# A change to a kernel

A Trainium2 kernel in raw Bass. Each change is traced through the code before it is run; then its result is given, and at the end why.

## The inputs

From the reference program:

~~~python
D_MODEL = 1024
BATCH = 1
SEQ = 256
DEPTH = 1
DEC_BATCH = 1
DEC_SEQ = 64
PAST_LEN = 128
CHUNK = 64
A_HEADS = 8
A_DK = 128
A_DV = 128
D_A = A_HEADS * A_DK
D_B = D_MODEL // 2
CONV_K = 31
N_EXPERTS = 16
N_GROUPS = 4
EXP_PER_GROUP = N_EXPERTS // N_GROUPS
TOP_K = 2
D_FF = D_MODEL
MASK_SCORE = -1.0e4
N_IN = 4 * D_A + 2 * D_B + 2 * D_MODEL
SPLITS = [D_A, 2 * D_A, 3 * D_A, 4 * D_A, 4 * D_A + D_B, 4 * D_A + 2 * D_B,
          4 * D_A + 2 * D_B + D_MODEL]
DN_ALPHA = (2 * DEPTH) ** 0.25
DN_BETA = (8 * DEPTH) ** -0.25
LN_EPS = 1e-5
kernel_name = "hgrn2_conformer_gated_moe_stream_step"
_drawn_inputs = setup_inputs
def setup_inputs(seed: int = 0) -> dict:
    key = jax.random.key(seed)
    ks = jax.random.split(key, 32)
    n = lambda i, s: jax.random.normal(ks[i], s, jnp.float32)
    return {
        "x_prompt": n(0, (BATCH, SEQ, D_MODEL)),
        "x_sample": n(1, (DEC_BATCH, DEC_SEQ, D_MODEL)),
        "state_hgrn": 0.3 * n(2, (DEPTH, DEC_BATCH, A_HEADS, A_DK, A_DV)),
        "state_conv": 0.5 * n(3, (DEPTH, DEC_BATCH, CONV_K - 1, D_B)),
        "ln_in_g": 1.0 + 0.05 * n(4, (D_MODEL,)),
        "ln_in_b": 0.05 * n(5, (D_MODEL,)),
        "w_in": n(6, (DEPTH, D_MODEL, N_IN)) * D_MODEL ** -0.5,
        "lb_logits": 0.5 * n(7, (DEPTH, D_A)),
        "hg_norm_g": 1.0 + 0.05 * n(8, (DEPTH, A_DV)),
        "w_o_a": n(9, (DEPTH, D_A, D_MODEL)) * (D_A ** -0.5 * DN_BETA),
        "conv_w": n(10, (DEPTH, CONV_K, D_B)) * CONV_K ** -0.5,
        "conv_b": 0.02 * n(11, (DEPTH, D_B)),
        "cn_g": 1.0 + 0.05 * n(12, (DEPTH, D_B)),
        "cn_b": 0.05 * n(13, (DEPTH, D_B)),
        "w_o_b": n(14, (DEPTH, D_B, D_MODEL)) * (D_B ** -0.5 * DN_BETA),
        "w_out": n(15, (DEPTH, D_MODEL, D_MODEL)) * (D_MODEL ** -0.5 * DN_BETA),
        "ln1_g": 1.0 + 0.05 * n(16, (DEPTH, D_MODEL)),
        "ln1_b": 0.05 * n(17, (DEPTH, D_MODEL)),
        "w_router": n(18, (D_MODEL, N_EXPERTS)) * D_MODEL ** -0.5,
        "router_bias": 0.01 * n(19, (N_EXPERTS,)),
        "w_gate_e": n(20, (DEPTH, N_EXPERTS, D_MODEL, D_FF)) * D_MODEL ** -0.5,
        "w_up_e": n(21, (DEPTH, N_EXPERTS, D_MODEL, D_FF)) * D_MODEL ** -0.5,
        "w_down_e": n(22, (DEPTH, N_EXPERTS, D_FF, D_MODEL)) * (D_FF ** -0.5 * DN_BETA),
        "ln2_g": 1.0 + 0.05 * n(23, (DEPTH, D_MODEL)),
        "ln2_b": 0.05 * n(24, (DEPTH, D_MODEL)),
    }
def setup_inputs(seed=0):
    import zlib
    import numpy as np
    out = dict(_drawn_inputs(seed))
    spreads = {}
    factors = {'state_hgrn': 6.875, 'hg_norm_g': 4.051, 'conv_b': 4.279, 'cn_g': 4.054, 'cn_b': 3.331}
    for name, (base, spread) in spreads.items():
        noise = np.random.default_rng([zlib.crc32(name.encode()), seed]).standard_normal(out[name].shape)
        drawn = base * np.exp(spread * noise) if base else spread * noise
        out[name] = __import__('jax').numpy.asarray(drawn.astype(out[name].dtype))
    for name, factor in factors.items():
        out[name] = (out[name] * factor).astype(out[name].dtype)
    return out
~~~

## The kernel

This version passes the check below. Parts that the changes do not touch are left out, as marked.

~~~python
from contextlib import ExitStack
import concourse.bass as bass
from concourse import mybir
F32 = mybir.dt.float32
BF16 = mybir.dt.bfloat16
I32 = mybir.dt.int32
ALU = mybir.AluOpType
ACT = mybir.ActivationFunctionType
AX_X = mybir.AxisListType.X
P = 128
D = 1024
KT = D // P
SEQ, DEC = 256, 64
T = SEQ + DEC
HEADS = 8
DB = 512
CT = DB // P
TAPS = 31
HALO = TAPS - 1
UW = HALO + SEQ + HALO + DEC
CW = UW - HALO
NE = 16
GR = 4
CAP = 64
PAIRS = NE // 2
ROUNDS = T // CAP
RING = 4
EPS = 1e-5
ALPHA = 2.0 ** 0.25
QSCALE = float(P) ** -0.5
MASK_SCORE = -1.0e4
TILES = [(0, 128), (128, 128), (256, 64)]
# ... lines 33 to 35 left out
COFF = {"ident": 0, "reset": 128, "tri": 128 + T, "i64": 256 + T, "i16": 320 + T, "i4": 336 + T}
CWID = 340 + T
Q0, F0, V0, G0, UA0, UB0, GA0, GB0 = 0, D, 2 * D, 3 * D, 4 * D, 4 * D + DB, 5 * D, 6 * D
# ... lines 39 to 43 left out
    for t0, _ in TILES:
# ... lines 45 to 55 left out
class Chain:
    def __init__(self, eng, sem, per=0):
        self.eng, self.sem, self.per, self.base, self.n = eng, sem, per, 0, 0
    def turn(self, i):
        self.base, self.n = (i * self.per if self.per else 0), 0
    def __call__(self, ins):
        self.n += 1
        ins.then_inc(self.sem, 1)
        self.eng.wait_ge(self.sem, self.base + self.n)
    def end(self):
        assert self.n == self.per, (self.n, self.per)
def signal(eng, ins, sem, value):
    ins.then_inc(sem, 1)
    eng.wait_ge(sem, value)
def build(nc, a, o):
    with ExitStack() as ctx:
        def sb(name, shape, dt=F32):
            return ctx.enter_context(nc.sbuf_tensor(name, shape, dt))
        def sem(name):
            return ctx.enter_context(nc.semaphore(name))
        ring = sb("ring", [P, RING, 2, 4, D])
        slots = ring[:, RING - 1].rearrange("p b k n -> p b (k n)")
        cst = sb("cst", [P, CWID])
        ones_t = sb("ones", [P, P])
        ones = ones_t[:, :]
# ... lines 81 to 90 left out
        stats = sb("stats", [P, 3, 2, 6])
        mv = sb("mv", [P, 3, 2])
        rstd3 = sb("rstd3", [P, 3])
# ... lines 94 to 96 left out
        ar = sb("ar", [P, AR])
        ps = ctx.enter_context(nc.psum_tensor("ps", [P, 8, 512], F32))
# ... lines 99 to 107 left out
        tri = cst[:, COFF["tri"]:COFF["tri"] + P]
        i64 = cst[:, COFF["i64"]:COFF["i64"] + CAP]
        i16 = cst[:, COFF["i16"]:COFF["i16"] + NE]
        i4 = cst[:, COFF["i4"]:COFF["i4"] + GR]
        x0f, gb0, rows_a, hrows_a, maskf = carve(0, 3 * D, 2 * D, DB, P, 8 * P)
        x0 = x0f.rearrange("p (t n) -> p t n", t=3)
        gb0 = gb0.rearrange("p (g n) -> p g n", g=2)
# ... lines 115 to 123 left out
        X = [ring[:, 0, b].rearrange("p k n -> p (k n)")[:, 0:XW] for b in range(2)]
        mTf, sgbf, sgtf, t12f, cnf, csq = carve(0, KT * T, KT * T, 2 * T, 2 * T, CT * T, CT * CW)
        gb1f, ncv = carve(7680, 2 * D, 2 * DB)
        crs = acc
        mT = mTf.rearrange("p (k n) -> p k n", k=KT)
        sgb = sgbf.rearrange("p (k n) -> p k n", k=KT)
        sgt = sgtf.rearrange("p (b n) -> p b n", b=2)
        t12 = t12f.rearrange("p (b n) -> p b n", b=2)
        cn = cnf.rearrange("p (c n) -> p c n", c=CT)
        csq = csq.rearrange("p (c n) -> p c n", c=CT)
        ncv = ncv.rearrange("p (s n) -> p s n", s=2)
        gb1 = gb1f.rearrange("p (g n) -> p g n", g=2)
        x1 = mid[:, 0:3 * D].rearrange("p (t n) -> p t n", t=3)
        g2 = mid[:, 3 * D:4 * D]
        x1T = xT
        b2, yaccf, wrt, rb, L16, S16, Z16, M16, N16, O1, O2, GT16, PS6, G3, G4, rt, cur, cnt, cnti, eXT, ehs, eh, ehT, eos, ePm, eGm, eGT = carve(
            0, D, 3 * D, KT * NE, NE, *[48] * 8, 72, 24, 24, 144, 18, 20, 4, KT * P, D, D, KT * P, D, 384, 384, 384)
        yacc = yaccf.rearrange("p (t n) -> p t n", t=3)
        eXT, ehT = (v.rearrange("p (k n) -> p k n", k=KT) for v in (eXT, ehT))
        ePm, eGm, eGT = (v.rearrange("p (t n) -> p t n", t=3) for v in (ePm, eGm, eGT))
        wrt = wrt.rearrange("p (k n) -> p k n", k=KT)
# ... lines 145 to 148 left out
        rt = rt.rearrange("p (w t n) -> p w t n", w=3, t=3)
        cur = cur.rearrange("p (w t e) -> p w t e", w=3, t=3)
        flag = cnti[:, 0:1].bitcast(I32)
        const_in, mask_in, rows_in, hrows_in, gb0_in = (sem(n) for n in ("const_in", "mask_in", "rows_in", "hrows_in", "gb0_in"))
        x_in = [sem(f"x_in{t}") for t in range(3)]
# ... lines 154 to 162 stand in the diff
        names = ("f_done q_done g_done v_done e_ready ls_ready w_ready k_ready b_ready dr_ready dl_ready kexp_ready E_ready q_sb gc_ready gx_ready sg_ready "
                 "eb_ready kde_ready xr_ready xl_ready a_done am_ready as_ready qeb_ready kdec_ready kT_done kT_sb s_done sa_sb o_done "
                 "osq_ready rms_done rstd_ready rstd_exp o_out so_ready so_stored hc_dve hp_dve hc_act hp_act hc_pool hp_pool ho_dve v_sb round")
        h = {n: sem(n) for n in names.split()}
        tailT_done, tail_sb, tail_stored = sem("tailT_done"), sem("tail_sb"), sem("tail_stored")
        cmean_done, cdiff_ready, csq_ready, cvar_done, crs_ready, cz_ready, cn_ready = (
# ... lines 169 to 182 stand in the diff
        w_in, w_oa, w_ob, w_out = a["w_in"][0], a["w_o_a"][0], a["w_o_b"][0], a["w_out"][0]
        w_in_k = w_in.rearrange("(k p) n -> p k n", p=P)
# ... lines 185 to 195 stand in the diff
        def bcast(v, n):
            return v.rearrange("(o n) -> o n", o=1).to_broadcast([P, n])
        @block.sync
        def _(sp):
            sp.dma_start(x0[:, 0, :], xp[0]).then_inc(x_in[0], 16)
            sp.dma_start(x0[:, 1, :], xp[1]).then_inc(x_in[1], 16)
            sp.dma_start(x0[0:DEC, 2, :], xs).then_inc(x_in[2], 16)
            sp.dma_start(cst[:, :], a["consts"]).then_inc(const_in, 16)
            sp.dma_start(gb0[:, 0, :], bcast(a["ln_in_g"], D)).then_inc(gb0_in, 16)
            sp.dma_start(gb0[:, 1, :], bcast(a["ln_in_b"], D)).then_inc(gb0_in, 16)
            sp.dma_start(rows_a[0:TAPS, :], a["conv_w"][0]).then_inc(rows_in, 16)
            sp.dma_start(rows_a[31:32, :], a["conv_b"]).then_inc(rows_in, 16)
            sp.dma_start(rows_a[32:33, :], a["cn_g"]).then_inc(rows_in, 16)
            sp.dma_start(rows_a[33:34, :], a["cn_b"]).then_inc(rows_in, 16)
            sp.dma_start(rows_a[34:64, :], a["state_conv"][0, 0]).then_inc(rows_in, 16)
            sp.dma_start(hrows_a[0:8, :], a["lb_logits"].rearrange("o (h n) -> (o h) n", h=8)).then_inc(hrows_in, 16)
            sp.dma_start(hrows_a[8:9, :], a["hg_norm_g"]).then_inc(hrows_in, 16)
# ... lines 213 to 222 stand in the diff
                    sp.dma_start(sh[:, b, s], cols(first, c)).then_inc(wh_in[b], 16)
            def load_state(i, b):
                sp.dma_start(hSst[:, b, :], a["state_hgrn"][0, 0, bass.ds(2 * i + b, 1)].rearrange("o p n -> (o p) n")).then_inc(st_in[b], 16)
            def load_tail(i, b):
                c = 2 * i + b
                sp.dma_start(stl[:, b, 0:8], cols(GA0, c)).then_inc(wt_in[b], 16)
                sp.dma_start(stl[:, b, 8:16], cols(GB0, c)).then_inc(wt_in[b], 16)
                sp.dma_start(stl[:, b, 16:24], w_oa_k[:, :, bass.ds(c * P, P)]).then_inc(wt_in[b], 16)
            for b in range(2):
                load_head(0, b)
# ... lines 233 to 238 stand in the diff
                    load_head(i, b)
                    sp.wait_ge(h["so_ready"], 2 * i + b - 1)
                    sp.wait_ge(h["o_done"], 2 * i + b - 1)
# ... lines 242 to 275 stand in the diff
            with sp.Fori(1, PAIRS // 2) as i:
                for g in range(12):
                    sp.wait_ge(e["group_used"], 12 * i + g - RING + 1)
                    load_group(i, g)
            sp.wait_ge(routed, 1)
            more = sp.value_load(flag[0:1, :], min_val=0, max_val=1)
            with sp.If(more != 0):
                with sp.Fori(1, ROUNDS) as r:
                    with sp.Fori(0, PAIRS // 2) as i:
                        for g in range(12):
                            sp.wait_ge(e["group_used"], 6 * PAIRS * r + 12 * i + g - RING + 1)
                            load_group(i, g)
        @block.tensor
        def _(pe):
            def mm(out, lhsT, rhs, start, stop):
                return pe.matmul(out, lhsT, rhs, start=start, stop=stop)
# ... lines 292 to 295 left out
            for c in range(CT):
                pe.transpose(ps[:, 7, c * 64:c * 64 + 64], rows_a[0:64, c * P:c * P + P], ident[0:64, 0:64])
            pe.transpose(ps[:, 7, 256:265], hrows_a[0:9, :], ident[0:9, 0:9]).then_inc(rowsT_done, 1)
            def to_features(src, ready, done, copied, banks):
                for t, (_, n) in enumerate(TILES):
                    pe.wait_ge(ready, t + 1)
                    for hf in range(2):
                        bank = banks[2 * t + hf]
                        if bank in banks[:2 * t + hf]:
                            pe.wait_ge(copied, banks.index(bank) + 1)
                        for k in range(4):
                            last = pe.transpose(ps[:, bank, k * P:k * P + n], src[0:n, t, (4 * hf + k) * P:(4 * hf + k + 1) * P], ident[0:n, 0:n])
                        last.then_inc(done, 1)
            to_features(x0, x0_ready, x0T_done, x0T_sb, X0_BANKS)
            def project(bank, w):
                for k in range(KT):
                    last = mm(ps[:, bank, 0:T], w[:, k, :], xT[:, k, :], k == 0, k == KT - 1)
                return last
            pe.wait_ge(x0T_sb, 6)
            def cur_f(i, b, first):
# ... lines 316 to 318 left out
                project(0, sh[:, b, 0]).then_inc(h["f_done"], 1)
            def cur_q(i, b, first, after_rms):
# ... lines 321 to 324 left out
                project(1, sh[:, b, 1]).then_inc(h["q_done"], 1)
            def cur_g(i, b, first):
                if not first:
                    pe.wait_ge(h["sg_ready"], 2 * i + b)
                project(2, sh[:, b, 2]).then_inc(h["g_done"], 1)
            def cur_v(i, b, first):
                if not first:
                    pe.wait_ge(h["v_sb"], 2 * i + b)
                for t, (t0, n) in enumerate(TILES):
                    for k in range(KT):
                        last = mm(ps[0:n, 3, t * P:t * P + P], xT[:, k, t0:t0 + n], sh[:, b, 3, k, :], k == 0, k == KT - 1)
                last.then_inc(h["v_done"], 1)
            def levels(i, b, t, first):
                t0, n = TILES[t]
# ... lines 339 to 343 left out
                for lv in range(8):
# ... lines 345 to 352 left out
                    last = mm(ps[0:n, 4 + lv // 4, (lv % 4) * P:(lv % 4) * P + n], lo, ro, True, True)
                last.then_inc(h["a_done"], 1)
            def prev_kT(i, b, first):
# ... lines 356 to 358 left out
                for t, (t0, n) in enumerate(TILES):
                    last = pe.transpose(ps[0:n, 7, t * P:t * P + P], hkde[:, t0:t0 + n], ident)
                last.then_inc(h["kT_done"], 1)
            def prev_states(i, b):
# ... lines 363 to 365 left out
                for t, (t0, n) in enumerate(TILES):
                    last = mm(ps[:, 7, t * P:t * P + P], hkT[0:n, t, :], hV[0:n, t, :], True, True)
                last.then_inc(h["s_done"], 1)
            def prev_out(i, b, first):
# ... lines 370 to 379 left out
                mm(ps[:, 6, 256:320], hSst[:, b, :], hqeb[:, 256:320], True, False)
                pe.wait_ge(h["as_ready"], 3 * n1 + 3)
                mm(ps[:, 6, 256:320], hV[0:64, 2, :], hAS[0:64, 2, 0:64], False, True).then_inc(h["o_done"], 1)
            def rms(i, b):
# ... lines 384 to 386 left out
                mm(ps[:, 1, 0:T], ones, hosq, True, True).then_inc(h["rms_done"], 1)
# ... lines 388 to 408 left out
            last_rms = False
            head_turn((0, 0), None, None, first=True)
            head_turn((0, 1), (0, 0), None, first_prev=True)
            with pe.Fori(1, 4) as i:
# ... lines 413 to 423 stand in the diff
            prev_kT(3, 1, False)
            levels(3, 1, 2, False)
            prev_states(3, 1)
            pe.wait_ge(h["rstd_ready"], 7)
# ... lines 428 to 434 left out
            mm(ps[:, 4, 0:T], ones, hosq, True, True).then_inc(h["rms_done"], 1)
# ... lines 436 to 439 left out
            def tail(i, b, first):
# ... lines 441 to 443 left out
                for s, src in enumerate((xT, xT, oT)):
                    if first and s == 2 and b == 0:
                        pe.wait_ge(u_ready, 4)
                    for k in range(KT):
                        last = mm(ps[:, 3 * b + s, 0:T], stl[:, b, 8 * s + k, :], src[:, k, :], k == 0, k == KT - 1)
                last.then_inc(t_done, 1)
# ... lines 450 to 455 left out
            for c in range(CT):
                last = mm(ps[:, 6, 0:CW], ones, cT[:, c, :], c == 0, c == CT - 1)
            last.then_inc(cmean_done, 1)
            tail(3, 0, False)
            pe.wait_ge(csq_ready, 1)
            for c in range(CT):
                last = mm(ps[:, 7, 0:CW], ones, csq[:, c, :], c == 0, c == CT - 1)
            last.then_inc(cvar_done, 1)
            tail(3, 1, False)
            pe.wait_ge(crs_ready, 1)
            for s in range(2):
                for c in range(CT):
                    last = pe.transpose(ps[0:HALO, 6 + s, c * P:c * P + P], utail[:, c, s, :], ident)
# ... lines 469 to 491 stand in the diff
                    if b == 1:
                        last.then_inc(mix_done, 1)
            to_features(x1, x1_ready, x1T_done, x1T_sb, X1_BANKS)
            pe.wait_ge(x1T_sb, 6)
            pe.wait_ge(wrt_in, 16)
            for t, (t0, n) in enumerate(TILES):
                for k in range(KT):
                    last = mm(ps[0:n, 4, t * NE:t * NE + NE], x1T[:, k, t0:t0 + n], wrt[:, k, :], k == 0, k == KT - 1)
            last.then_inc(logit_done, 1)
# ... lines 501 to 507 stand in the diff
            def both(bank, lhs, g):
                for kk in range(4):
                    k = 4 * (g % 2) + kk
                    for hf in range(2):
                        for m in range(2):
                            last = mm(ps[64 * m:64 * m + 64, bank + hf, :], lhs[:, k, 64 * m:64 * m + 64], ring[:, g % RING, m, kk, hf * 512:hf * 512 + 512],
                                      k == 0, k == KT - 1)
                return last
            def group(g, i):
                pe.wait_ge(group_in[g % RING], 32 * (12 // RING) * i + 32 * (g // RING) + 32)
            def expert_pair(i, b, first):
                n = 2 * i + b
                pe.wait_ge(e["pick_ready"], n + 1)
                if not first:
                    pe.wait_ge(e["y_added"], 6 * n)
                for k in range(KT):
# ... lines 524 to 529 stand in the diff
                pe.wait_ge(e["eXT_a"], n + 1)
                pe.wait_ge(e["eXT_b"], n + 1)
                for g in range(6 * b, 6 * b + 4):
                    group(g, i)
                    both(0 if g < 6 * b + 2 else 2, eXT, g).then_inc(e["group_used"], 1)
                pe.wait_ge(e["eh_ready"], n + 1)
                for k in range(KT):
                    last = pe.transpose(ps[:, 4 + k // 4, (k % 4) * P:(k % 4) * P + P], eh[:, k * P:k * P + P], ident)
                last.then_inc(e["ehT_done"], 1)
                pe.wait_ge(e["ehT_a"], n + 1)
                pe.wait_ge(e["ehT_b"], n + 1)
                pe.wait_ge(e["eGT_sb"], n + 1)
                for g in range(6 * b + 4, 6 * b + 6):
                    group(g, i)
                    both(6, ehT, g).then_inc(e["group_used"], 1)
                pe.wait_ge(e["eos_ready"], n + 1)
                for t, (_, c) in enumerate(TILES):
                    for hf in range(2):
                        j = 2 * t + hf
                        if j >= 4:
                            pe.wait_ge(e["y_added"], 6 * n + j - 3)
                        mm(ps[0:c, 2 + j % 4, :], eGT[:, t, 0:c], eos[:, hf * 512:hf * 512 + 512], True, True).then_inc(e["y_done"], 1)
# ... lines 552 to 563 left out
        def _(act):
            step = Chain(act, act_step)
# ... lines 566 to 573 left out
            def copy_features(dst, done, copied, banks):
                for t, (t0, n) in enumerate(TILES):
                    for hf in range(2):
                        act.wait_ge(done, 2 * t + hf + 1)
                        src = ps[:, banks[2 * t + hf], :].rearrange("p (k n) -> p k n", k=4)[:, :, 0:n]
# ... lines 579 to 625 left out
            def tile_exp(i, b, first):
# ... lines 627 to 631 left out
                for t, (t0, c) in enumerate(TILES):
                    last = act.activation(hkde[:, t0:t0 + c], hb[:, t0:t0 + c], ACT.Exp, scale=-1.0, bias=hb[:, t0 + c - 1:t0 + c])
# ... lines 634 to 697 left out
            def conv_gate(i, b):
                n = 2 * i + b
                act.wait_ge(u_done, n + 1)
# ... lines 701 to 709 left out
            def tail(i, b, first=False):
                n = 2 * i + b
                act.wait_ge(t_done, n + 1)
# ... lines 713 to 715 left out
                dst = sgb[:, bass.ds(n, 1), :].rearrange("p o n -> p (o n)")
                signal(act, act.activation(dst, ps[:, 3 * b + 1, 0:T], ACT.Sigmoid), sgt_ready, 2 * n + 2)
# ... lines 718 to 726 left out
            act.wait_ge(cvar_done, 1)
            step(act.activation(crs, ps[:, 7, 0:CW], ACT.Ln, bias=eps1[:, :], scale=1.0 / DB))
            signal(act, act.activation(crs, crs, ACT.Exp, scale=-0.5), crs_ready, 1)
            act.wait_ge(cz_ready, 1)
            for c in range(CT):
                for s, (dst, src) in enumerate(((slice(0, SEQ), slice(0, SEQ)), (slice(SEQ, T), slice(SEQ + HALO, CW)))):
                    signal(act, act.activation(cn[:, c, dst], cT[:, c, src], ACT.Silu, scale=vt[:, c, 32:33], bias=vt[:, c, 33:34]), cn_ready, 2 * c + s + 1)
            tail(3, 1)
            act.wait_ge(tailT_done, 1)
            for s in range(2):
# ... lines 737 to 751 stand in the diff
                act.wait_ge(e["eGT_done"], n + 1)
                signal(act, act.activation(eGT[:, :, :].rearrange("p t n -> p (t n)")[:, 0:T], ps[:, 6, 0:T], ACT.Copy), e["eGT_sb"], n + 1)
                act.wait_ge(e["group_used"], 6 * n + 2)
                signal(act, act.activation(ehs, ps[:, 0:2, :].rearrange("p b n -> p (b n)"), ACT.Silu), e["silu_ready"], n + 1)
                act.wait_ge(e["ehT_done"], n + 1)
                signal(act, act.activation(ehT[:, 0:4, :], ps[:, 4, :].rearrange("p (k n) -> p k n", k=4), ACT.Copy), e["ehT_a"], n + 1)
                act.wait_ge(e["group_used"], 6 * n + 6)
                signal(act, act.activation(eos, ps[:, 6:8, :].rearrange("p b n -> p (b n)"), ACT.Copy), e["eos_ready"], n + 1)
# ... lines 760 to 766 left out
            rstd_of(var2, rstd2, step)
            act.wait_ge(tail_stored, 32)
            act.wait_ge(h["so_stored"], 256)
            for t, (t0, c) in enumerate(TILES):
                act.wait_ge(y_ready, t + 1)
                dst = o["y_prompt"][0, t0:t0 + c] if t < 2 else o["y_sample"][0]
                act.dma_start(dst, yacc[0:c, t, :]).then_inc(y_stored, 16)
            act.wait_ge(y_stored, 48)
        @block.gpsimd
        def _(pool):
            cc = Chain(pool, h["hc_pool"], 12)
            pc = Chain(pool, h["hp_pool"], 6)
            def key_decay(i, b):
# ... lines 780 to 782 left out
                for lv, hs in enumerate(LV):
# ... lines 784 to 786 left out
                    ins = pool.tensor_tensor(xv, bv[:, :, hs - 1:hs].to_broadcast([P, w // (2 * hs), hs]), bv[:, :, 0:hs], ALU.subtract)
# ... lines 788 to 790 left out
            def key_side(i, b):
# ... lines 792 to 794 left out
                for lv, hs in enumerate(LV):
# ... lines 796 to 798 left out
                    ins = pool.tensor_tensor(xv, xv, kv, ALU.mult)
# ... lines 800 to 803 left out
            def level_sums(i, b, tiles, first):
# ... lines 805 to 807 left out
                for t in tiles:
# ... lines 809 to 815 left out
                    pc(pool.tensor_tensor(am[:, lo:lo + left, 0:w], am[:, lo:lo + left, 0:w], am[:, lo + 4:lo + 4 + left, 0:w], ALU.add))
                    rest = 2
                    pc(pool.tensor_tensor(am[:, lo:lo + rest, 0:w], am[:, lo:lo + rest, 0:w], am[:, lo + 2:lo + 2 + rest, 0:w], ALU.add))
                    signal(pool, pool.tensor_tensor(hAS[0:w, t, 0:w], am[:, lo, 0:w], am[:, lo + 1, 0:w], ALU.add), h["as_ready"], 3 * n + t + 1)
# ... lines 820 to 839 left out
        def _(dve):
            step = Chain(dve, dve_step)
            step(dve.memset(one1[:, :], 1.0))
            step(dve.memset(eps1[:, :], EPS))
            step(dve.memset(mv[:, :, :], 1.0))
            step(dve.memset(ones, 1.0))
            signal(dve, dve.memset(uc[:, :, 0:HALO], 0.0), setup_done, 1)
# ... lines 847 to 856 stand in the diff
                ins = dve.bn_aggr(mv[0:n, t, :], stats[0:n, t, :, :].rearrange("p s n -> p (s n)"))
# ... lines 858 to 865 stand in the diff
            step(dve.tensor_copy(vt[:, :, :].rearrange("p c n -> p (c n)"), ps[:, 7, 0:256]))
            step(dve.tensor_copy(hv[:, :], ps[:, 7, 256:265]))
            step(dve.tensor_tensor(lb[:, :], hv[:, 0:8], hv[:, 0:8], ALU.subtract))
            signal(dve, dve.tensor_scalar(olb[:, :], lb[:, :], -1.0, 1.0, ALU.mult, ALU.add), params_ready, 1)
            dve.wait_ge(x0T_done, 6)
            cc = Chain(dve, h["hc_dve"], 15)
            pc = Chain(dve, h["hp_dve"], 1)
            def forget_in(i, b, first):
# ... lines 874 to 876 left out
                cc(dve.scalar_tensor_tensor(hls, ps[:, 0, 0:T], 0.0, he, ALU.min, ALU.subtract))
                if not first:
                    dve.wait_ge(h["a_done"], 3 * n - 3)
                signal(dve, dve.tensor_tensor(hk[:, b, :], hls, ps[:, 0, 0:T], ALU.subtract), h["ls_ready"], n + 1)
                cc(dve.tensor_tensor(hls, hls, hw, ALU.add))
# ... lines 882 to 884 left out
                signal(dve, dve.tensor_tensor_scan(hb, reset, hls, 0.0, ALU.mult, ALU.add), h["b_ready"], n + 1)
            def level_decay(i, b):
                n = 2 * i + b
                for lv, hs in enumerate(LV):
# ... lines 889 to 891 left out
                    ins = dve.tensor_tensor(xv[:, :, hs:2 * hs], bv[:, :, hs:2 * hs], bv[:, :, hs - 1:hs].to_broadcast([P, w // (2 * hs), hs]), ALU.subtract)
                    if lv < 6:
                        cc(ins)
                signal(dve, ins, h["dr_ready"], n + 1)
# ... lines 896 to 907 left out
            def query_side(i, b):
# ... lines 909 to 911 left out
                for lv, hs in enumerate(LV):
# ... lines 913 to 915 left out
                    ins = dve.tensor_tensor(xv, xv, qv, ALU.mult)
# ... lines 917 to 1021 left out
            step(dve.tensor_scalar(crs, ps[:, 6, 0:CW], 1.0 / DB, None, ALU.mult))
            for c in range(CT):
                ins = dve.tensor_tensor(cT[:, c, :], cT[:, c, :], crs, ALU.subtract)
                if c < CT - 1:
                    step(ins)
            signal(dve, ins, cdiff_ready, 1)
            tail(3, 0)
            dve.wait_ge(crs_ready, 1)
            for c in range(CT):
                ins = dve.tensor_tensor(cT[:, c, :], cT[:, c, :], crs, ALU.mult)
                if c < CT - 1:
                    step(ins)
            signal(dve, ins, cz_ready, 1)
            tail(3, 1)
            step(dve.tensor_scalar(alI, ident, ALPHA, None, ALU.mult))
            bc = Chain(dve, mb_step)
            for d in range(KT):
                dve.wait_ge(yb_done, d + 1)
                bc(dve.tensor_tensor(t12[:, d % 2, :], ps[:, (1, 2, 4, 5)[d % 4], 0:T], sgb[:, d, :], ALU.mult))
                signal(dve, dve.tensor_tensor(mT[:, d, :], mT[:, d, :], t12[:, d % 2, :], ALU.add), mb_ready, d + 1)
            def stats1(t, n):
                dve.wait_ge(mix_done, t + 1)
# ... lines 1044 to 1060 stand in the diff
                rs(dve.tensor_copy(L16[0:n, t, :], ps[0:n, 4, t * NE:t * NE + NE]))
            mx = cnt[:, 0:3]
            w3 = [P, 3, NE]
            def b3(v):
                return v.rearrange("p (t o) -> p t o", o=1).to_broadcast(w3)
            def bi(v):
                return v.rearrange("p (o n) -> p o n", o=1).to_broadcast(w3)
            rs(dve.tensor_reduce(mx, L16, AX_X, ALU.max))
            signal(dve, dve.tensor_tensor(L16, L16, b3(mx), ALU.subtract), lmax_ready, 1)
            dve.wait_ge(lexp_ready, 1)
            rs(dve.tensor_reduce(mx, L16, AX_X, ALU.add))
            rs(dve.reciprocal(mx, mx))
            rs(dve.tensor_tensor(S16, L16, b3(mx), ALU.mult))
            dve.wait_ge(rb_in, 16)
            rs(dve.tensor_tensor(Z16, S16, bi(rb), ALU.add))
            zg = Z16.rearrange("p t (g s) -> p (t g) s", g=GR)
            rs(dve.tensor_tensor(PS6[:, :, 0:3], zg[:, :, 0:3], zg[:, :, 1:4], ALU.add))
            rs(dve.tensor_tensor(PS6[:, :, 3:5], zg[:, :, 0:2], zg[:, :, 2:4], ALU.add))
            rs(dve.tensor_tensor(PS6[:, :, 5:6], zg[:, :, 0:1], zg[:, :, 3:4], ALU.add))
            gsc, gone = G3[:, 0:3, :], G3[:, 3:6, :]
            rs(dve.tensor_reduce(gsc.rearrange("p t g -> p (t g)"), PS6, AX_X, ALU.max))
            def first_best(score, one, idx, n, work):
# ... lines 1083 to 1085 left out
                rs(dve.tensor_reduce(mx, score, AX_X, ALU.max))
                rs(dve.tensor_tensor(one, score, bb(mx), ALU.is_equal))
                rs(dve.tensor_scalar(work, one, -1.0e3, 1.0e3, ALU.mult, ALU.add))
                rs(dve.tensor_tensor(work, work, ib, ALU.add))
                rs(dve.tensor_reduce(mx, work, AX_X, ALU.min))
                rs(dve.tensor_tensor(one, work, bb(mx), ALU.is_equal))
            first_best(gsc, gone, i4, GR, G4[:, 0:3, :])
            def by_group(v):
                return v.rearrange("p t (g o) -> p (t g) o", o=1).to_broadcast([P, 3 * GR, NE // GR])
            mg = M16.rearrange("p t (g s) -> p (t g) s", g=GR)
            rs(dve.tensor_tensor(mg, zg, by_group(gone), ALU.mult))
            rs(dve.tensor_scalar(G4[:, 0:3, :], gone, -MASK_SCORE, MASK_SCORE, ALU.mult, ALU.add))
            rs(dve.tensor_tensor(mg, mg, by_group(G4[:, 0:3, :]), ALU.add))
            first_best(M16, O1, i16, NE, N16)
            rs(dve.scalar_tensor_tensor(M16, O1, -1.0e9, M16, ALU.mult, ALU.add))
            first_best(M16, O2, i16, NE, N16)
            rs(dve.tensor_tensor(O1, O1, O2, ALU.add))
            rs(dve.tensor_tensor(GT16, O1, S16, ALU.mult))
            rs(dve.tensor_reduce(mx, GT16, AX_X, ALU.add))
            rs(dve.reciprocal(mx, mx))
            rs(dve.tensor_tensor(rt[:, 2], GT16, b3(mx), ALU.mult))
            rs(dve.memset(O1[64:128, 2, :], 0.0))
            rs(dve.memset(rt[64:128, 2, 2, :], 0.0))
            signal(dve, dve.tensor_copy(rt[:, 1], O1), chosen, 1)
            dve.wait_ge(pos_done, 1)
            rs(dve.tensor_copy(rt[:, 0], ps[:, 5, 0:3 * NE].rearrange("p (t n) -> p t n", t=3)))
# ... lines 1112 to 1130 stand in the diff
                dve.wait_ge(e["eXT_done"], n + 1)
                signal(dve, dve.tensor_copy(eXT[:, 4:8, :], ps[:, 5, :].rearrange("p (k n) -> p k n", k=4)), e["eXT_b"], n + 1)
                dve.wait_ge(e["group_used"], 6 * n + 4)
                dve.wait_ge(e["silu_ready"], n + 1)
                signal(dve, dve.tensor_tensor(eh, ehs, ps[:, 2:4, :].rearrange("p b n -> p (b n)"), ALU.mult), e["eh_ready"], n + 1)
                dve.wait_ge(e["ehT_done"], n + 1)
                signal(dve, dve.tensor_copy(ehT[:, 4:8, :], ps[:, 5, :].rearrange("p (k n) -> p k n", k=4)), e["ehT_b"], n + 1)
                for t, (_, c) in enumerate(TILES):
                    for hf in range(2):
                        j = 2 * t + hf
# ... lines 1141 to 1146 stand in the diff
            with dve.If(more != 0):
                with dve.Fori(1, ROUNDS) as r:
                    dve.tensor_scalar(rt[:, 0], rt[:, 0], float(-CAP), None, ALU.add).then_inc(h["round"], 1)
                    with dve.Fori(0, PAIRS) as p:
# ... lines 1151 to 1165 stand in the diff
_OUTS = [("y_prompt", (1, SEQ, D)), ("y_sample", (1, DEC, D)), ("new_hgrn_prompt", (1, 1, HEADS, P, P)), ("new_conv_prompt", (1, 1, HALO, DB)),
         ("new_hgrn_sample", (1, 1, HEADS, P, P)), ("new_conv_sample", (1, 1, HALO, DB))]
def kernel(**inputs):
    import numpy as _np
    import concourse.bacc as _bacc
# ... lines 1171 to 1182 left out
    return tuple(r.results[0][f"out_{name}"] for name, _ in _OUTS)
~~~

## The check

Each version is built for the chip and then run in the instruction-level simulator with its race detector on. The run must end, and the outputs must be finite and agree with the reference within bounds. A version can fail by a data race, a semaphore race, a deadlock, NaN or inf, wrong values, a read of memory that it has not written, or a refusal by the build. The simulator fills memory that was never written with NaN and refuses most reads of bytes that still belong to an earlier tile.

## Change 1, to the kernel above

~~~diff
--- before.py
+++ after.py
@@ -154,9 +154,9 @@
         setup_done, dve_step, act_step = sem("setup_done"), sem("dve_step"), sem("act_step")
         var0, rstd0, x0_ready, x0T_done, x0T_sb = (sem(n) for n in ("var0", "rstd0", "x0_ready", "x0T_done", "x0T_sb"))
         rowsT_done, params_ready = sem("rowsT_done"), sem("params_ready")
-        wu_in = [sem(f"wu_in{b}") for b in range(2)]
+        wu_in = [sem(f"wu_in{c}") for c in range(CT)]
         u_done, sgu_ready, u_ready, conv_done, conv_step = (sem(n) for n in ("u_done", "sgu_ready", "u_ready", "conv_done", "conv_step"))
-        wb_in = [sem(f"wb_in{b}") for b in range(2)]
+        wb_in = sem("wb_in")
         yb_done, mb_ready, mb_step = sem("yb_done"), sem("mb_ready"), sem("mb_step")
         wh_in = [sem(f"wh_in{b}") for b in range(2)]
         st_in = [sem(f"st_in{b}") for b in range(2)]
@@ -169,14 +169,14 @@
             sem(n) for n in ("cmean_done", "cdiff_ready", "csq_ready", "cvar_done", "crs_ready", "cz_ready", "cn_ready"))
         wt_in = [sem(f"wt_in{b}") for b in range(2)]
         t_done, sgt_ready, m_ready, m_step = (sem(n) for n in ("t_done", "sgt_ready", "m_ready", "m_step"))
-        wo_in = [sem(f"wo_in{b}") for b in range(2)]
+        wo_in = sem("wo_in")
         gb1_in, gb2_in, wrt_in, rb_in = (sem(n) for n in ("gb1_in", "gb2_in", "wrt_in", "rb_in"))
         mix_done, var1, rstd1, x1_ready, x1T_done, x1T_sb = (sem(n) for n in ("mix_done", "var1", "rstd1", "x1_ready", "x1T_done", "x1T_sb"))
-        mix_tile, var1t = sem("mix_tile"), sem("var1t")
+        yacc_ready = sem("yacc_ready")
         logit_done, route_step, lmax_ready, lexp_ready, chosen, pos_done, routed = (
             sem(n) for n in ("logit_done", "route_step", "lmax_ready", "lexp_ready", "chosen", "pos_done", "routed"))
         group_in = [sem(f"group_in{g}") for g in range(RING)]
-        names = ("group_used pick_ready eXT_done eXT_a eXT_b eGT_done eGT_sb gate_done up_done silu_ready eh_ready ehT_done ehT_a ehT_b "
+        names = ("group_used pick_ready gpick_ready eXT_done eXT_a eXT_b eGT_done eGT_sb gate_done up_done silu_ready eh_ready ehT_done ehT_a ehT_b "
                  "down_done eos_ready y_done y_added e_dve e_act")
         e = {n: sem(n) for n in names.split()}
         var2, rstd2, y_ready, y_stored, norm_step, norm_act = (sem(n) for n in ("var2", "rstd2", "y_ready", "y_stored", "norm_step", "norm_act"))
@@ -185,11 +185,11 @@
         w_oa_k = w_oa.rearrange("(k p) n -> p k n", p=P)
         w_ob_k = w_ob.rearrange("(k p) n -> p k n", p=P)
         w_out_k = w_out.rearrange("(k p) n -> p k n", p=P)
-        su = slots[:, :, 0:2048].rearrange("p b (s k n) -> p b s k n", s=2, k=KT)
+        su = ring[:, 1].rearrange("p b k n -> p (b k n)").rearrange("p (c s k n) -> p c s k n", c=CT, s=2, k=KT)
         sh = slots[:, :, :].rearrange("p b (s k n) -> p b s k n", s=4, k=KT)
-        sob = slots[:, :, 0:2048].rearrange("p b (k n) -> p b k n", n=DB)
+        sob = ring[:, 2, 0]
         stl = slots[:, :, 0:24 * P].rearrange("p b (k n) -> p b k n", n=P)
-        so = slots[:, :, :].rearrange("p b (k n) -> p b k n", n=D)
+        so = ring[:, 1].rearrange("p b k n -> p (b k) n")
         xp = a["x_prompt"][0].rearrange("(t p) n -> t p n", p=P)
         xs = a["x_sample"][0]
         block = ctx.enter_context(nc.Block())
@@ -213,10 +213,9 @@
             sp.dma_start(maskf, a["masks"]).then_inc(mask_in, 16)
             def cols(first, c):
                 return w_in_k[:, :, bass.ds(first + c * P, P)]
-            def load_u(i, b):
-                c = 2 * i + b
-                sp.dma_start(su[:, b, 0], cols(UA0, c)).then_inc(wu_in[b], 16)
-                sp.dma_start(su[:, b, 1], cols(UB0, c)).then_inc(wu_in[b], 16)
+            def load_u(c):
+                sp.dma_start(su[:, c, 0], cols(UA0, c)).then_inc(wu_in[c], 16)
+                sp.dma_start(su[:, c, 1], cols(UB0, c)).then_inc(wu_in[c], 16)
             def load_head(i, b):
                 c = 2 * i + b
                 for s, first in enumerate((F0, Q0, G0, V0)):
@@ -233,6 +232,9 @@
             sp.wait_ge(x0T_done, 6)
             for b in range(2):
                 load_state(0, b)
+            for c in range(CT):
+                load_u(c)
+            sp.dma_start(sob, w_ob_k).then_inc(wb_in, 16)
             with sp.Fori(1, 4) as i:
                 for b in range(2):
                     sp.wait_ge(h["v_done"], 2 * i + b - 1)
@@ -242,34 +244,34 @@
                     load_state(i, b)
             for b in range(2):
                 sp.wait_ge(h["v_done"], 7 + b)
-                load_u(0, b)
-            for b in range(2):
-                sp.wait_ge(u_done, b + 1)
-                load_u(1, b)
-            for b in range(2):
-                sp.wait_ge(u_done, 3 + b)
                 load_tail(0, b)
+            sp.wait_ge(u_done, 4)
+            sp.dma_start(so, w_out_k).then_inc(wo_in, 16)
             with sp.Fori(1, 4) as i:
                 for b in range(2):
                     sp.wait_ge(t_done, 2 * i + b - 1)
                     load_tail(i, b)
-            for b in range(2):
-                sp.wait_ge(t_done, 7 + b)
-                sp.dma_start(sob[:, b], w_ob_k[:, :, b * DB:b * DB + DB]).then_inc(wb_in[b], 16)
-            for b in range(2):
-                sp.wait_ge(yb_done, 4 * b + 4)
-                sp.dma_start(so[:, b], w_out_k[:, 4 * b:4 * b + 4, :]).then_inc(wo_in[b], 16)
+            sp.wait_ge(cvar_done, 1)
             sp.dma_start(gb1[:, 0, :], bcast(a["ln1_g"][0], D)).then_inc(gb1_in, 16)
             sp.dma_start(gb1[:, 1, :], bcast(a["ln1_b"][0], D)).then_inc(gb1_in, 16)
+            sp.wait_ge(cn_ready, 8)
+            sp.dma_start(g2, bcast(a["ln2_g"][0], D)).then_inc(gb2_in, 16)
             wg, wu, wd = (a[n][0].rearrange("e (s k p) n -> s p e k n", p=P, s=2) for n in ("w_gate_e", "w_up_e", "w_down_e"))
             def load_group(i, g):
                 src = (wg, wu, wd)[g % 6 // 2][g % 2]
                 for m in range(2):
                     sp.dma_start(ring[:, g % RING, m], src[:, bass.ds(4 * i + 2 * (g // 6) + m, 1)].rearrange("p o k n -> p (o k) n")).then_inc(group_in[g % RING], 16)
-            for g in range(RING - 1):
-                load_group(0, g)
+            load_group(0, 0)
+            sp.wait_ge(t_done, 8)
+            load_group(0, 3)
+            sp.wait_ge(yb_done, 8)
+            load_group(0, 2)
+            sp.wait_ge(mb_ready, 8)
+            sp.dma_start(wrt, a["w_router"].rearrange("(k p) n -> p k n", p=P)).then_inc(wrt_in, 16)
+            sp.dma_start(rb, bcast(a["router_bias"], NE)).then_inc(rb_in, 16)
             sp.wait_ge(mix_done, 3)
-            load_group(0, 3)
+            load_group(0, 1)
+            sp.dma_start(b2, bcast(a["ln2_b"][0], D)).then_inc(gb2_in, 16)
             for g in range(RING, 12):
                 sp.wait_ge(e["group_used"], g - RING + 1)
                 load_group(0, g)
@@ -413,11 +415,11 @@
                 head_turn((i, 0), (i - 1, 1), (i - 1, 0))
                 head_turn((i, 1), (i, 0), (i - 1, 1))
             def conv_proj(i, b):
-                pe.wait_ge(wu_in[b], i * 32 + 32)
+                pe.wait_ge(wu_in[2 * i + b], 32)
                 if i:
                     pe.wait_ge(u_ready, b + 1)
-                project(2 * b, su[:, b, 0])
-                project(2 * b + 1, su[:, b, 1]).then_inc(u_done, 1)
+                project(2 * b, su[:, 2 * i + b, 0])
+                project(2 * b + 1, su[:, 2 * i + b, 1]).then_inc(u_done, 1)
             rms(3, 0)
             levels(3, 1, 0, False)
             levels(3, 1, 1, False)
@@ -469,23 +471,22 @@
             last.then_inc(tailT_done, 1)
             pe.wait_ge(m_ready, 7)
             pe.wait_ge(cn_ready, 8)
+            pe.wait_ge(wb_in, 16)
             for d in range(KT):
-                if d % 4 == 0:
-                    pe.wait_ge(wb_in[d // 4], 16)
                 if d == 2:
                     pe.wait_ge(m_ready, 8)
                 if d >= 4:
                     pe.wait_ge(mb_ready, d - 3)
                 for k in range(CT):
-                    last = mm(ps[:, (1, 2, 4, 5)[d % 4], 0:T], sob[:, d // 4, k, (d % 4) * P:(d % 4) * P + P], cn[:, k, :], k == 0, k == CT - 1)
+                    last = mm(ps[:, (1, 2, 4, 5)[d % 4], 0:T], sob[:, k, d * P:d * P + P], cn[:, k, :], k == 0, k == CT - 1)
                 last.then_inc(yb_done, 1)
             pe.wait_ge(mb_ready, 8)
+            pe.wait_ge(wo_in, 16)
             for b in range(2):
-                pe.wait_ge(wo_in[b], 16)
                 for t, (t0, n) in enumerate(TILES):
                     for k in range(4 * b, 4 * b + 4):
                         for hf in range(2):
-                            last = mm(ps[0:n, 2 * t + hf, :], mT[:, k, t0:t0 + n], so[:, b, k % 4, hf * 512:hf * 512 + 512], k == 0, k == KT - 1)
+                            last = mm(ps[0:n, 2 * t + hf, :], mT[:, k, t0:t0 + n], so[:, k, hf * 512:hf * 512 + 512], k == 0, k == KT - 1)
                         if k == 0:
                             for kk in range(KT):
                                 mm(ps[0:n, 2 * t + kk // 4, (kk % 4) * P:(kk % 4) * P + P], xT[:, kk, t0:t0 + n], alI, False, False)
@@ -501,7 +502,7 @@
             pe.wait_ge(chosen, 1)
             for t in range(3):
                 for s in range(t + 1):
-                    mm(ps[:, 5, t * NE:t * NE + NE], tri if s == t else ones, rt[:, 1, s, :], s == 0, s == t)
+                    last = mm(ps[:, 5, t * NE:t * NE + NE], tri if s == t else ones, rt[:, 1, s, :], s == 0, s == t)
             for s in range(3):
                 last = mm(ps[:, 5, 3 * NE:4 * NE], ones, rt[:, 1, s, :], s == 0, s == 2)
             last.then_inc(pos_done, 1)
@@ -524,6 +525,7 @@
                     for t, (_, c) in enumerate(TILES):
                         last = mm(ps[:, 4 + k // 4, (k % 4) * P:(k % 4) * P + P], x1[0:c, t, k * P:k * P + P], ePm[0:c, t, :], t == 0, t == 2)
                 last.then_inc(e["eXT_done"], 1)
+                pe.wait_ge(e["gpick_ready"], n + 1)
                 for t, (_, c) in enumerate(TILES):
                     last = pe.transpose(ps[:, 6, t * P:t * P + c], eGm[0:c, t, :], ident[0:c, 0:c])
                 last.then_inc(e["eGT_done"], 1)
@@ -737,15 +739,13 @@
                 signal(act, act.activation(ncv[0:HALO, s, :], ps[0:HALO, 6 + s, :], ACT.Copy), tail_sb, s + 1)
                 act.dma_start(o[("new_conv_prompt", "new_conv_sample")[s]][0, 0], ncv[0:HALO, s, :]).then_inc(tail_stored, 16)
             act.preload_act_table_set("natural_log_exp_and_others")
-            act.wait_ge(mix_done, 3)
-            act.dma_start(g2, bcast(a["ln2_g"][0], D)).then_inc(gb2_in, 16)
-            act.dma_start(b2, bcast(a["ln2_b"][0], D)).then_inc(gb2_in, 16)
-            act.dma_start(wrt, a["w_router"].rearrange("(k p) n -> p k n", p=P)).then_inc(wrt_in, 16)
-            act.dma_start(rb, bcast(a["router_bias"], NE)).then_inc(rb_in, 16)
             rstd_of(var1, rstd1, step)
             copy_features(x1T, x1T_done, x1T_sb, X1_BANKS)
             act.wait_ge(lmax_ready, 1)
             signal(act, act.activation(L16, L16, ACT.Exp), lexp_ready, 1)
+            act.wait_ge(x1_ready, 3)
+            for t, (_, n) in enumerate(TILES):
+                signal(act, act.activation(yacc[0:n, t, :], x1[0:n, t, :], ACT.Copy, scale=ALPHA), yacc_ready, t + 1)
             def expert_pair(n, first):
                 act.wait_ge(e["eXT_done"], n + 1)
                 signal(act, act.activation(eXT[:, 0:4, :], ps[:, 4, :].rearrange("p (k n) -> p k n", k=4), ACT.Copy), e["eXT_a"], n + 1)
@@ -847,10 +847,10 @@
             def norm_stats(halves, t, n, ch):
                 for hf in range(2):
                     ch(dve.bn_stats(stats[0:n, t, hf, :], halves[hf]))
-            def norm_apply(dst, src, t, n, g, b, ready, ch):
-                ch(dve.tensor_scalar(dst, src, mv[0:n, t, 0:1], rstd3[0:n, t:t + 1], ALU.subtract, ALU.mult))
-                ch(dve.tensor_tensor(dst, dst, g, ALU.mult))
-                signal(dve, dve.tensor_tensor(dst, dst, b, ALU.add), ready, t + 1)
+            def norm_apply(dst, src, t, n, g, b, rstd, ready, ch):
+                ch(dve.scalar_tensor_tensor(dst, src, mv[0:n, t, 0:1], g, ALU.subtract, ALU.mult))
+                dve.wait_ge(rstd, t + 1)
+                signal(dve, dve.scalar_tensor_tensor(dst, dst, rstd3[0:n, t:t + 1], b, ALU.mult, ALU.add), ready, t + 1)
             for t, (_, n) in enumerate(TILES):
                 dve.wait_ge(x_in[t], 16)
                 norm_stats([x0[0:n, t, 0:512], x0[0:n, t, 512:1024]], t, n, step)
@@ -858,8 +858,7 @@
                 signal(dve, ins, var0, t + 1)
             dve.wait_ge(gb0_in, 32)
             for t, (_, n) in enumerate(TILES):
-                dve.wait_ge(rstd0, t + 1)
-                norm_apply(x0[0:n, t, :], x0[0:n, t, :], t, n, gb0[0:n, 0, :], gb0[0:n, 1, :], x0_ready, step)
+                norm_apply(x0[0:n, t, :], x0[0:n, t, :], t, n, gb0[0:n, 0, :], gb0[0:n, 1, :], rstd0, x0_ready, step)
             dve.wait_ge(mask_in, 16)
             step(dve.tensor_copy(mask[:, :, :].rearrange("p l n -> p (l n)"), maskf))
             dve.wait_ge(rowsT_done, 1)
@@ -1044,17 +1043,15 @@
                 norm_stats([ps[0:n, 2 * t, :], ps[0:n, 2 * t + 1, :]], t, n, step)
                 signal(dve, dve.bn_aggr(mv[0:n, t, :], stats[0:n, t, :, :].rearrange("p s n -> p (s n)")), var1, t + 1)
             def apply1(t, n):
-                dve.wait_ge(rstd1, t + 1)
-                norm_apply(x1[0:n, t, :], ps[0:n, 2 * t:2 * t + 2, :].rearrange("p b n -> p (b n)"), t, n, gb1[0:n, 0, :], gb1[0:n, 1, :], x1_ready, step)
+                norm_apply(x1[0:n, t, :], ps[0:n, 2 * t:2 * t + 2, :].rearrange("p b n -> p (b n)"), t, n, gb1[0:n, 0, :], gb1[0:n, 1, :], rstd1, x1_ready, step)
             dve.wait_ge(gb1_in, 32)
             stats1(0, 128)
+            apply1(0, 128)
             stats1(1, 128)
-            apply1(0, 128)
+            apply1(1, 128)
             stats1(2, 64)
-            apply1(1, 128)
             apply1(2, 64)
             rs = Chain(dve, route_step)
-            rs(dve.memset(yacc[:, :, :], 0.0))
             rs(dve.memset(L16, 0.0))
             dve.wait_ge(logit_done, 1)
             for t, (_, n) in enumerate(TILES):
@@ -1112,19 +1109,20 @@
             rs(dve.tensor_reduce(cnt[:, 4:5], ps[:, 5, 3 * NE:4 * NE], AX_X, ALU.max))
             rs(dve.tensor_scalar(cnt[:, 5:6], cnt[:, 4:5], float(CAP), None, ALU.is_gt))
             signal(dve, dve.tensor_copy(flag, cnt[:, 5:6]), routed, 1)
-            ec = Chain(dve, e["e_dve"], 12)
+            ec = Chain(dve, e["e_dve"], 11)
             def picks(n, p):
                 ec.turn(n)
                 ec(dve.tensor_copy(cur, rt[:, :, :, bass.ds(2 * p, 2)]))
                 for t in range(3):
                     for m in range(2):
-                        ec(dve.tensor_scalar(ePm[:, t, 64 * m:64 * m + 64], i64, cur[:, 0, t, m:m + 1], cur[:, 1, t, m:m + 1], ALU.is_equal, ALU.mult))
+                        pick = ec if (t, m) != (2, 1) else lambda ins: signal(dve, ins, e["pick_ready"], n + 1)
+                        pick(dve.tensor_scalar(ePm[:, t, 64 * m:64 * m + 64], i64, cur[:, 0, t, m:m + 1], cur[:, 1, t, m:m + 1], ALU.is_equal, ALU.mult))
                 for t in range(3):
                     for m in range(2):
                         ins = dve.tensor_scalar(eGm[:, t, 64 * m:64 * m + 64], i64, cur[:, 0, t, m:m + 1], cur[:, 2, t, m:m + 1], ALU.is_equal, ALU.mult)
                         if (t, m) != (2, 1):
                             ec(ins)
-                signal(dve, ins, e["pick_ready"], n + 1)
+                signal(dve, ins, e["gpick_ready"], n + 1)
                 ec.end()
             def expert_pair(n, p):
                 picks(n, p)
@@ -1141,6 +1139,8 @@
                         dve.wait_ge(e["y_done"], 6 * n + j + 1)
                         yv = yacc[0:c, t, hf * 512:hf * 512 + 512]
                         signal(dve, dve.tensor_tensor(yv, yv, ps[0:c, 2 + j % 4, :], ALU.add), e["y_added"], 6 * n + j + 1)
+            dve.wait_ge(yacc_ready, 3)
+            dve.wait_ge(tail_stored, 32)
             with dve.Fori(0, PAIRS) as p:
                 expert_pair(p, p)
             more = dve.value_load(flag[0:1, :], min_val=0, max_val=1)
@@ -1151,15 +1151,18 @@
                         dve.wait_ge(h["round"], r)
                         expert_pair(PAIRS * r + p, p)
             ns = Chain(dve, norm_step)
-            for t, (_, n) in enumerate(TILES):
-                ns(dve.scalar_tensor_tensor(yacc[0:n, t, :], x1[0:n, t, :], ALPHA, yacc[0:n, t, :], ALU.mult, ALU.add))
+            def stats2(t, n):
                 norm_stats([yacc[0:n, t, 0:512], yacc[0:n, t, 512:1024]], t, n, ns)
-                ins = dve.bn_aggr(mv[0:n, t, :], stats[0:n, t, :, :].rearrange("p s n -> p (s n)"))
-                signal(dve, ins, var2, t + 1)
+                signal(dve, dve.bn_aggr(mv[0:n, t, :], stats[0:n, t, :, :].rearrange("p s n -> p (s n)")), var2, t + 1)
+            def apply2(t, n):
+                norm_apply(yacc[0:n, t, :], yacc[0:n, t, :], t, n, g2[0:n, :], b2[0:n, :], rstd2, y_ready, ns)
             dve.wait_ge(gb2_in, 32)
-            for t, (_, n) in enumerate(TILES):
-                dve.wait_ge(rstd2, t + 1)
-                norm_apply(yacc[0:n, t, :], yacc[0:n, t, :], t, n, g2[0:n, :], b2[0:n, :], y_ready, ns)
+            stats2(0, 128)
+            apply2(0, 128)
+            stats2(1, 128)
+            apply2(1, 128)
+            stats2(2, 64)
+            apply2(2, 64)
 _INS = ["x_prompt", "x_sample", "state_hgrn", "state_conv", "ln_in_g", "ln_in_b", "w_in", "lb_logits", "hg_norm_g", "w_o_a",
         "conv_w", "conv_b", "cn_g", "cn_b", "w_o_b", "w_out", "ln1_g", "ln1_b", "w_router", "router_bias", "w_gate_e",
         "w_up_e", "w_down_e", "ln2_g", "ln2_b"]
~~~

### Trace

1. Hunks in order.
- Semaphores: `wu_in` becomes 4, `wb_in` and `wo_in` single; `yacc_ready` and `gpick_ready` are new.
- Views: `su` and `so` move to `ring[:, 1]`, `sob` to `ring[:, 2, 0]`.
- SP: `load_u(c)` and `sob` are issued early; tails start after `v_done` 7, 8; `so` after `u_done` 4; `gb1` after `cvar_done`; `g2` after `cn_ready` 8; groups load in order 0, 3, 2, 1; `wrt`, `rb`, `b2` move from ACT.
- PE: new indices and waits; a harmless `last =`; a `gpick_ready` wait.
- ACT: four DMAs and the `mix_done` 3 wait go; ACT writes `yacc`.
- DVE: `norm_apply` has two ops; stats/apply reordered; `yacc` memset removed; `ec` per 11; waits on `yacc_ready`, `tail_stored`; LN2 rewritten.

2. Shapes. `ring[:, 1]` holds 2·4·1024 = 8192 floats. `su` needs 4·2·8·128 = 8192 and `so` 8·1024 = 8192. `sob` is [P, 4, 1024], matching `w_ob_k` (512 rows = 4 k). `sob[:, k, d*P:d*P+P]` for d = 7 reaches column 1024. No SBUF is added.

3. Do the early loads hit live data? `X` lives in `ring[:, 0, b]` and `slots` in `ring[:, 3]`, so slots 1 and 2 are free in the printed views. Lines 115 to 123, which define the head buffers, are left out.

4. Slot reuse.
- `load_tail(0, b)` overwrites `sh[:, b]` after `v_done` 7+b, the wait that guarded `load_u` into those bytes. `cur_v` reads `sh[:, b, 3]`; the PE's head order is left out.
- `so` overwrites `su` after `u_done` 4, raised by the last projection of c = 3. The Trainium skill, "TensorE: Matmul & The Clock Gate", states that matmuls end in program order, so all `su` reads are over.
- `wu_in[c]` receives two DMAs, 32, and is waited at 32 once.
- Group 3 overwrites `stl` after `t_done` 8, group 2 overwrites `sob` after `yb_done` 8, group 1 overwrites `so` after `mix_done` 3. Each is the last reader's increment.
- Group 0 overwrites `X` after `cvar_done`, `cn_ready` 8; PE's last `levels` precedes `cvar_done`. `group_in` counts stay 32 per slot load.

5. SP deadlock? `u_done` 4 needs only `su`, already issued. The tail loop ends at `t_done` 6 (i=3, b=1); PE raises `cvar_done` after `tail(3, 0)`, whose load was issued at `t_done` 5. `cn_ready` 8 needs `crs_ready`, `cz_ready`, neither behind SP. `mix_done` needs `wo_in`, issued earlier. DVE's `gb1_in` wait needs DMAs issued before all of these. No cycle.

6. Arena offsets, taking `carve` as consecutive floats. Mid phase: `mT` 0–2560, `sgb` 2560–5120, `sgt` 5120–5760, `t12` 5760–6400, `cn` 6400–7680, `csq` from 7680 with 4·350 = 1400, to 9080. `gb1` 7680–9728, `ncv` 9728–10752. Expert phase: `b2` 0–1024, `yacc` 1024–4096, `wrt` 4096–4224, `rb` 4224–4240; the small tiles end at 4624+72+24+24+144+18+20+4 = 4930; `eXT` 4930–5954, `ehs` –6978, `eh` –8002, `ehT` –9026, `eos` –10050, `ePm` –10434, `eGm` –10818.

7. `gb1` over `csq`: PE's reads finish at `cvar_done`, which SP now waits for. Closed.

8. `wrt`, `rb` lie in `sgb[:, 4]` (3840–4160) and `sgb[:, 5]`. Its last reader is DVE's `t12 = ps * sgb[:, d]`, chained by `bc` before `mb_ready` d+1. `sp.wait_ge(mb_ready, 8)` covers it. `b2` lies over `mT`, read by the mix matmuls; it follows `sp.wait_ge(mix_done, 3)`.

9. `g2 = mid[:, 3072:4096]` is now written at `cn_ready` 8, before `tail(3, 1)` is known complete. What occupies those bytes? The definitions of `cT`, `oT`, `utail` are left out. `cn_ready` 8 ends ACT's reads of `cT`, which suits `cT`; any overlap with `oT` or `utail` cannot be seen.

10. ACT's `yacc` write, 1024–4096, covers `mT` and `sgb`. `act.wait_ge(x1_ready, 3)` follows DVE's `stats1(2)`, which waits `mix_done` 3. `yacc[64:128, 2]` is never written; every printed reader uses `0:c`. DVE waits `yacc_ready` 3 before the first add. The residual ALPHA·x1 is now the seed instead of a final add: same sum.

11. ACT lost `wait_ge(mix_done, 3)`; it guarded the four DMAs. `rstd_of(var1, ...)` takes `var1` as its own guard (body left out).

12. Interleaving `stats1(0), apply1(0), stats1(1)`: apply1(0) waits `rstd1` 1 before `var1` 2 is raised. The old order raised `var1` 2, waited `rstd1` 1, then raised `var1` 3, so `rstd_of` never needed all three. Could it need 2 before giving 1? Its body is left out; a per-tile form meets both orders. For LN2 the same function is used. Race: ACT reads `mv[:, t]` and writes `rstd3[:, t]` while DVE reads `mv[0:n, t, 0:1]`: read against read. DVE's `bn_aggr` for t+1 comes after the `rstd` t+1 wait.

13. PSUM: `mix_done` 1 is raised in pass b = 1 after tile 0, banks 0, 1; PE then writes banks 2 to 5. apply1(0) reads 0, 1. Transposes of x1 tile 0 can now start before stats1(1) reads banks 2, 3. Previously tile 0 was ready before apply1(1) read those banks, so `X1_BANKS` (left out) already had to avoid 2 to 5 for tile 0. Tile 1's transposes previously preceded apply1(2) likewise. No new overlap arises.

14. `norm_apply` arithmetic: ((x − mean)·g)·rstd + b equals the old form. `scalar_tensor_tensor` with one PSUM input `src`, SBUF `g`, SBUF pointer scalar: the Trainium skill, "PSUM — Partial Sum Buffer", allows one PSUM tensor input. All SBUF operands start at partition 0. The first op is chained before the second reads `dst`.

15. `picks`: `ec` counts 1 copy + 5 `ePm` + 5 `eGm` = 11, matching `per`. `pick_ready` n+1 sits on the sixth `ePm` write, the five before it already waited. PE gathers after `pick_ready`, transposes `eGm` after `gpick_ready`. For n = 1, DVE rewrites `ePm` after `eXT_done` 1; `eGm` after `ehT_done` 1, which follows the `eGm` transposes in PE order. `cur` is rewritten after the signalled last `eGm` op.

16. `ePm`, `eGm` overlay `ncv` (9728–10752), read by the store DMAs. `dve.wait_ge(tail_stored, 32)` orders them. ACT's `eos` write follows `group_used`, downstream of `pick_ready`. ACT also waits `tail_stored` 32 later: two waits on the full count.

17. `gb2_in` gets `g2` and `b2`, waited at 32, both landed. `wrt_in`, `rb_in` waits remain on PE and DVE.

18. Weighing. No printed line yields a fault. The riskiest new accesses are the `wrt`/`rb` loads over `sgb`, closed by `sp.wait_ge(mb_ready, 8)`, and the early `g2` load, resting on `sp.wait_ge(cn_ready, 8)` with the layout of `mid` unseen. A race there is the residual possibility. The forecast is a pass.

Verdict before the run: it passes the check (chance of passing: 66 in 100).

### Result

The version passed the check.

## Why change 1 passed

A near version failed with a data race:

~~~text
RaceCondition: Single-core race (core 0)
WRITE(ar) without proper synchronization with prior op READ(ar) that updates tail_stored to 16, but this WRITE only waited on tail_stored >= 0. The prior op is SDMA packets on HWDGE queue of Activation (qActDynamicHW) engines 0,1,2,3,4,5,6,7,8,9,10,11,12,13,14 (#16 on engine 0).
Prior Instruction I-3121 : ACT DMACopy wait:S[tail_sb]>=1 out=[dt.float32@out_new_conv_prompt_set:[[512, 30], [1, 512]]] in=[dt.float32@ar_set+9728:[[11950, 30], [1, 512]]] queue=qActDynamicHW mode=Copy oob_is_err=True cce_op=AluOpType.bypass single_packet=False ant_dge_precooked=True  update:S[tail_stored]+=16
[cut]
~~~

From that version to this one:

~~~diff
--- before.py
+++ after.py
@@ -1141,4 +1141,5 @@
                         signal(dve, dve.tensor_tensor(yv, yv, ps[0:c, 2 + j % 4, :], ALU.add), e["y_added"], 6 * n + j + 1)
             dve.wait_ge(yacc_ready, 3)
+            dve.wait_ge(tail_stored, 32)
             with dve.Fori(0, PAIRS) as p:
                 expert_pair(p, p)
~~~

The change reorders loads over an arena, `ar`, that later phases reuse. The rule comes from the code's layout and the Trainium skill's "DMA: Bandwidth & Descriptors": only the full semaphore count shows that a DMA has finished, so bytes that a DMA reads may be rewritten after that count.

`carve(7680, 2 * D, 2 * DB)` puts `ncv` at 9728–10752. The message's prior op is the ACT store of `new_conv_prompt` from `ar_set+9728`, 30 rows of 512, so `ncv[0:HALO, 0, :]` at 9728–10240. The expert carve puts `eos` at 9026–10050 and `ePm` at 10050–10434. The writer is cut from the message; in the printed code the first write to those bytes after the store is DVE's first `ePm` write in `picks`, at 10050–10114, and the only differing line is `dve.wait_ge(tail_stored, 32)`, placed before the expert loop. It covers both stores, 16 each. `eos` is ordered through `pick_ready` and `group_used`.

The overlap also stands in the earlier kernel, which had no such DVE wait. It was likely protected by the four DMAs that ACT issued on the same queue after the stores: DVE waited on `rb_in`, and that page says a semaphore increment lands only after earlier writes from that SDMA engine. Moving them to SP removed this path. The message does not confirm this, and such cover on a chip is not run.

The trace in hindsight. Step 16 decided it: it placed `ePm` and `eGm` over `ncv` and named `dve.wait_ge(tail_stored, 32)`; step 6's 9728 matches the message.

Step 5 is false in two places: `u_done` 4 also needs `u_ready`, which `conv_proj` waits on when `i` is 1, and the `gb1` DMAs are issued after the waits on `u_done` 4, `t_done` 6 and `cvar_done`, not before them; its finding of no cycle held. Step 11 is incomplete: its list of what left with the ACT block misses the likely ordering of the stores through `rb_in`. Step 18 ranked `wrt`/`rb` and `g2` as riskiest, while the near version broke at `ncv`.

Steps 3, 4 (head order), 9, 12 and 13 rested on left-out lines; step 9's "suits `cT`" and step 12's per-tile `rstd_of` were guesses. The pass settles for the simulator that the early `g2` load, the slot 1 and 2 loads and the interleaved norm order neither race nor hang.

To carry over. When DMAs are moved from one issuing queue to another in a kernel that re-carves one SBUF arena per phase, compute the offsets of each later tile against the sources of stores still in flight. Have the first writer wait, directly or through a chain, on the store's full semaphore count.
